# A change to a kernel

A Trainium2 kernel in raw Bass. Each change is traced through the code before it is run; then its result is given, and at the end why.

## The inputs

From the reference program:

~~~python
D_MODEL = 1024
BATCH = 1
SEQ = 256
DEPTH = 1
DEC_BATCH = 8
DEC_SEQ = 8
PAST_LEN = 2048
PAGE_SIZE = 128
DN_HEADS = 8
DN_DK = 128
DN_DV = 128
DN_CONV = 4
DN_CHUNK = 64
GM_WIDTH = 1024
GM_GROUPS = 8
GM_CHUNK = 128
N_EXPERTS = 32
TOP_K = 4
D_EXPERT = 1024
SWIGLU_LIMIT = 7.0
SWIGLU_ALPHA = 1.702
MOE_BLOCK = 128
PLE_DIM = 256
EPS = 1e-6
QK_W = DN_HEADS * DN_DK
V_W = DN_HEADS * DN_DV
QKV_W = 2 * QK_W + V_W
IN_SIZES = (QKV_W, DN_HEADS, DN_HEADS, V_W, GM_WIDTH, GM_WIDTH, D_MODEL, D_MODEL)
IN_COLS = sum(IN_SIZES)
kernel_name = 'hybrid_gdn_chunkmlp_moe_step'
~~~

The reference program's inputs, by name, type and shape:

~~~text
x_prompt: float32 [1, 256, 1024]
x_sample: float32 [8, 8, 1024]
state_delta: float32 [1, 8, 8, 128, 128]
state_conv: float32 [1, 8, 3, 3072]
p_prompt: float32 [1, 1, 256, 256]
p_sample: float32 [1, 8, 8, 256]
norm1_g: float32 [1, 1024]
w_in: float32 [1, 1024, 8208]
conv_w: float32 [1, 4, 3072]
a_log: float32 [1, 8]
dt_bias: float32 [1, 8]
dn_norm_g: float32 [1, 128]
w_proj_a: float32 [1, 1024, 1024]
gm_ln_g: float32 [1, 1024]
gm_ln_b: float32 [1, 1024]
gm_ws: float32 [1, 8, 128, 128]
gm_bs: float32 [1, 8, 128]
w_proj_b: float32 [1, 1024, 1024]
w_out: float32 [1, 1024, 1024]
norm2_g: float32 [1, 1024]
router_w: float32 [1, 1024, 32]
router_b: float32 [1, 32]
moe_w1: float32 [1, 32, 1024, 2048]
moe_b1: float32 [1, 32, 2048]
moe_w2: float32 [1, 32, 1024, 1024]
moe_b2: float32 [1, 32, 1024]
norm3_g: float32 [1, 1024]
ple_w: float32 [1, 256, 1024]
ple_gate_w: float32 [1, 1024, 1024]
final_norm_g: float32 [1024]
~~~

## The kernel

This version passes the check below. Parts that the changes do not touch are left out, as marked.

~~~python
from contextlib import ExitStack
import numpy as np
import concourse.bass as bass
from concourse import mybir
F32 = mybir.dt.float32
BF16 = mybir.dt.bfloat16
I32 = mybir.dt.int32
U32 = mybir.dt.uint32
ALU = mybir.AluOpType
ACT = mybir.ActivationFunctionType
AX = mybir.AxisListType
P = 128
D = 1024
KD = D // P
SEQ, DB, DS = 256, 8, 8
TOK = SEQ + DB * DS
TILES = ((0, 128), (128, 128), (256, 64))
# ... lines 18 to 22 left out
NE, TOPK = 32, 4
SLOTS = 64
MAXB = NE + TOK * TOPK // SLOTS
PLE = 256
EPS = 1e-6
LIMIT, ALPHA = 7.0, 1.702
# ... lines 29 to 60 left out
def hybrid_layer(nc, t):
    ctx = ExitStack()
    with ctx:
        sems = {}
        def sem(name):
            if name not in sems:
                sems[name] = ctx.enter_context(nc.semaphore(name))
            return sems[name]
        arena_words = 53000
        arena = ctx.enter_context(nc.sbuf_tensor("arena", [P, arena_words], F32))
# ... lines 71 to 89 left out
        x_at = region(3 * D)
# ... lines 91 to 97 left out
        def cst(name, rows=P, cols=None):
            at, n = CONST[name]
            return arena[0:rows, cst_at + at:cst_at + at + (n if cols is None else cols)]
        ident = cst("ident")
        slots = [view(a, KD, 512) for a in slot_at]
# ... lines 103 to 135 left out
        GR, S, S0x = [heads(big_at + i * 1024) for i in range(3)]
# ... lines 137 to 183 left out
        def moe(*dims):
            n = int(np.prod(dims))
            if mo[0] < big_at and mo[0] + n > v_at:
                mo[0] = big_at
            v = view(mo[0], *dims) if len(dims) > 1 else arena[:, mo[0]:mo[0] + n]
            mo[0] += n
            assert mo[0] <= small_at
            return v
        h2T = moe(KD, TOK)
        h2 = moe(3, D)
        rw = moe(KD, NE)
        rbias = moe(NE)
        b12 = moe(D + 2 * D)
        b12c = arena[:, v_at:v_at + 3 * D // 2].bitcast(BF16)
        b12s = arena[:, v_at + 3 * D // 2:v_at + 3 * D].bitcast(BF16)
# ... lines 199 to 204 left out
        mask = moe(3, NE)
        gmat = moe(3, NE)
        pos = moe(3, NE)
        etmp = moe(3, NE)
        chosen = moe(3 * TOPK * NE)
        chosen_g = moe(3 * TOPK * NE)
        logitT = moe(TOK)
        posT = moe(TOK)
        gmT = moe(TOK)
        cnt = moe(16)
        Eb = moe(SLOTS)
        Eb3 = moe(SLOTS // 2).bitcast(BF16)
        Eb3f = moe(SLOTS)
        posb = moe(3, SLOTS)
# ... lines 219 to 227 stand in the diff
        g_sb, u_sb, s_sb, a_sb = moe(512), moe(512), moe(512), moe(512)
        actT = moe(4, P)
        y_sb = moe(512)
        fng = view(slot_at[uslot3], D)
# ... lines 232 to 243 stand in the diff
            return ps[:, b:b + 2, :].rearrange("p a (h c) -> p (a h) c", c=P)[:, :, 0:n]
        G01, G23, G45 = (lambda n=P: pair(2, n)), (lambda n=P: pair(4, n)), (lambda n=P: pair(6, n))
        def blocks64(bank):
            return ps[:, bank, :].rearrange("p (h c) -> p h c", c=HB)
# ... lines 248 to 278 left out
        before = [len([c for c in range(NCH) if c % FRONT_SLOTS == s]) for s in range(6)]
        uslot = [(u + 2) % 6 for u in range(6)]
        class Chain:
# ... lines 282 to 286 left out
            def wait(self):
                self.eng.wait_ge(self.s, self.n)
            def link(self, ins):
                self(ins)
                self.wait()
        block = ctx.enter_context(nc.Block())
        @block.sync
        def _(sp):
            sp.dma_start(x[:, 0:2, :], t["x_prompt"][0].rearrange("(a p) d -> p a d", p=P)).then_inc(sem("x_in"), 16)
            sp.dma_start(x[0:64, 2, :], t["x_sample"].rearrange("b s d -> (b s) d")).then_inc(sem("x_in"), 16)
            sp.dma_start(arena[:, cst_at:cst_at + NCONST], t["consts"]).then_inc(sem("consts_in"), 16)
# ... lines 298 to 303 left out
            for c in range(FRONT_SLOTS):
                sp.dma_start(slots[c], chunk_src[c]).then_inc(landed[c], 16)
# ... lines 306 to 309 left out
            def chunk(c):
                sp.wait_ge(proj_done, free_at[c - FRONT_SLOTS])
                sp.dma_start(slots[c % FRONT_SLOTS], chunk_src[c]).then_inc(landed[c % FRONT_SLOTS], 16)
# ... lines 313 to 316 left out
            for h in range(H):
# ... lines 318 to 328 left out
                sp.dma_start(lng, t["gm_ln_g"].broadcast_to([P, D])).then_inc(sem("mlp_in"), 16)
                sp.dma_start(lnb, t["gm_ln_b"].broadcast_to([P, D])).then_inc(sem("mlp_in"), 16)
# ... lines 331 to 336 left out
            sp.dma_start(b12[0:NE, 0:2 * D], t["moe_b1"][0]).then_inc(sem("router_in"), 16)
            sp.dma_start(b12[0:NE, 2 * D:3 * D], t["moe_b2"][0]).then_inc(sem("router_in"), 16)
# ... lines 339 to 370 left out
            nb = sp.value_load(tab[0:1, 96 + NE - 1:96 + NE], min_val=1, max_val=MAXB)
            for c in range(2):
                sp.wait_ge(used[uslot[c]], nb)
                sp.dma_start(slots[uslot[c]], wg[:, :, c * 512:(c + 1) * 512]).then_inc(landed[uslot[c]], 16)
            sp.wait_ge(used[uslot[2]], nb)
            sp.dma_start(slots[uslot[2]].rearrange("p k n -> p (k n)")[:, 0:2048].rearrange("p (k n) -> p k n", k=2),
                         t["ple_w"][0].rearrange("(k p) n -> p k n", p=P)).then_inc(landed[uslot[2]], 16)
            sp.wait_ge(used[uslot[3]], nb)
            sp.dma_start(ptok[:, 0:2, :], t["p_prompt"][0, 0].rearrange("(a p) d -> p a d", p=P)).then_inc(sem("ple_in"), 16)
            sp.dma_start(ptok[0:64, 2, :], t["p_sample"][0].rearrange("b s d -> (b s) d")).then_inc(sem("ple_in"), 16)
            sp.dma_start(fng, t["final_norm_g"].rearrange("(a d) -> a d", a=1).broadcast_to([P, D])).then_inc(sem("ple_in"), 16)
# ... lines 382 to 388 left out
        def _(pool):
# ... lines 390 to 466 left out
            part0, part1 = b12s[0:NE, :], b12c[0:NE, :]
            link = lambda ins, n: (ins.then_inc(sem("bias_chain"), 1), pool.wait_ge(sem("bias_chain"), n))
            link(pool.tensor_copy(part0, b12[0:NE, :]), 1)
            link(pool.tensor_tensor(b12[0:NE, :], b12[0:NE, :], part0, ALU.subtract), 2)
            link(pool.tensor_copy(part1, b12[0:NE, :]), 3)
            pool.dma_start(b12s[32:64, :], part1).then_inc(sem("bias_moved"), 16)
            link(pool.tensor_tensor(b12[0:NE, :], b12[0:NE, :], part1, ALU.subtract), 4)
# ... lines 474 to 479 stand in the diff
                return pe.matmul(out, lhsT, rhs, start=first, stop=last, skip_group_check=True)
            pe.wait_ge(sem("consts_in"), 16)
            pe.wait_ge(sem("rows_loaded"), 16 * 6)
            pe.transpose(pj[1][:, 0:121], rows_in[0:121, :], ident[0:121, 0:121]).then_inc(sem("rows_turned"), 1)
            for g in range(6):
                for i in range(4):
                    f = 4 * g + i
                    m = pe.transpose(ps[:, 2 + g, 24 * i:24 * i + 24], sc_rows[0:24, f * P:(f + 1) * P], ident[0:24, 0:24])
# ... lines 488 to 504 left out
            def rows(n, c, tt, lhs, ks=range(KD)):
# ... lines 506 to 520 left out
            for n in range(FT):
                features(n, n // 4, n % 4, hT)
                m = n - 3
                if 0 <= m < 2 * H:
# ... lines 525 to 529 left out
                    mm(ps[:, 2 + m % 6, 0:TOK], cst("ones"), sq[m % 2], True, True).then_inc(sem("sumsq_done"), 1)
# ... lines 531 to 543 left out
            def fill(halves=2):
                for _ in range(halves):
                    n, part = divmod(filled[0], 2)
# ... lines 547 to 719 left out
            for i in range(8):
                features(N_YB + i, C_PB + i // 4, i % 4, uT)
            pe.wait_ge(sem("merged"), KD)
# ... lines 723 to 736 stand in the diff
                for tt, (t0, tn) in enumerate(TILES[:2]):
                    m = pe.transpose(h2T_bank(k)[:, t0:t0 + tn], h2[0:tn, tt, k * P:(k + 1) * P], ident)
                m.then_inc(sem("hT_done"), 1)
# ... lines 740 to 743 left out
            for k in range(KD):
                m = pe.transpose(ps[:, 6, 64 * k:64 * k + 64], h2[0:64, 2, k * P:(k + 1) * P], ident[0:64, 0:64])
# ... lines 746 to 749 left out
            m.then_inc(sem("logits_done"), 1)
            pe.wait_ge(sem("logitT_ready"), 1)
# ... lines 752 to 794 stand in the diff
            nb = pe.value_load(tab[0:1, 96 + NE - 1:96 + NE], min_val=1, max_val=MAXB)
# ... lines 796 to 829 stand in the diff
                for u in range(4, 6):
                    s = uslot[u]
                    w = slots[s].rearrange("p k n -> p (k n)").rearrange("p (k n) -> p k n", k=4)
                    pe.wait_ge(landed[s], e * 16 + 16 * (before[s] + 1))
# ... lines 834 to 867 stand in the diff
                tt = min(n // 2, 2)
                t0, tn = TILES[tt]
                for k in range(kn):
                    if tt < 2:
                        m = mm(ps[:, bank, :], lhsT[:, k, t0:t0 + tn], weights(k, n % 2), k == 0, k == kn - 1)
                    else:
                        for g in range(2):
                            m = mm(ps[64 * g:64 * g + 64, bank, :], lhsT[:, k, t0:t0 + tn], weights(k, g), k == 0, k == kn - 1)
                return m
            def turn_h3(ks):
                pe.wait_ge(sem("xn_ready"), 9)
                for k in ks:
                    if k >= 3:
                        odd = (k - 3) % 2
                        pe.wait_ge(sem(("hT_ready", "hT_odd_ready")[odd]), KD + odd + (k - 3) // 2 + 1)
                    for tt, (t0, tn) in enumerate(TILES):
# ... lines 884 to 893 stand in the diff
            pe.wait_ge(sem("hT_ready"), KD + KD // 2)
            pe.wait_ge(sem("hT_odd_ready"), KD + 1 + KD // 2)
            for half in range(2):
                pe.wait_ge(landed[uslot[half]], 16 * (before[uslot[half]] + NE + 1))
# ... lines 898 to 904 stand in the diff
            ACTF = nc.scalar.activation
            def rms(tt, squares):
                tn = TILES[tt][1]
                ch.link(ACTF(squares[0:tn], x[0:tn, tt, :], ACT.Square, accum_out=ssq[0:tn, tt:tt + 1]))
                ACTF(rstd[0:tn, tt:tt + 1], ssq[0:tn, tt:tt + 1], ACT.Sqrt, bias=eps_col[0:tn], scale=1.0 / D).then_inc(sem("rms_ready"), 1)
# ... lines 910 to 915 left out
            for k in range(0, KD, 2):
                act.wait_ge(sem("hT_done"), k + 1)
                ACTF(hT[:, k, :], pj[k % 2][:, 0:TOK], ACT.Copy, scale=g1[:, k:k + 1]).then_inc(sem("hT_ready"), 1)
            def silu_part(n):
# ... lines 920 to 922 left out
                ACTF(sg[n % 2][:, 0:CW], cv[n % 2][:, 0:CW], ACT.Sigmoid).then_inc(sem("sig_done"), 1)
            act.wait_ge(sem("pool_zeroed"), 3)
            for n in range(FT):
# ... lines 926 to 931 left out
                ACTF(zpad[n % 3][:, 3:3 + SEQ], pj[n % 2][:, 0:SEQ], ACT.Copy).then_inc(bank_free[n % 2], 1)
# ... lines 933 to 935 left out
                if 0 <= m < 2 * H:
                    act.wait_ge(sem("sumsq_done"), m + 1)
                    ACTF(rs[:, m, :], ps[:, 2 + m % 6, 0:TOK], ACT.Copy).then_inc(sem("ln_done"), 1)
# ... lines 939 to 948 left out
            def keep(halves=2):
                for _ in range(halves):
                    n, part = divmod(left[0], 2)
# ... lines 952 to 955 left out
                    if N_V <= n < N_MA:
# ... lines 957 to 961 left out
                        else:
                            for g in range(2):
                                c0 = 512 * half + 256 * g
                                m = ACTF(vtok[0:64, 2, c0:c0 + 256], pj[n % 2][64 * g:64 * g + 64, 0:256], ACT.Copy)
                        m.then_inc(bank_free[n % 2], 1)
                    else:
                        dst = gateT if n < N_U else uT if n < N_V else maT if n < N_MB else mbT
                        i = (n - N_GATE) % 8 if n < N_V else (n - N_MA) % 8
                        ACTF(dst[:, i, :], pj[n % 2][:, 0:TOK], ACT.Copy).then_inc(bank_free[n % 2], 1)
            ch(ACTF(rs, rs, ACT.Ln, bias=cst("eps")))
            keep()
            ch.wait()
            ACTF(rs[:, 0:H], rs[:, 0:H], ACT.Exp, bias=cst("qscale"), scale=-0.5).then_inc(sem("rs_ready"), 1)
# ... lines 975 to 982 left out
            for tt, (t0, tn) in enumerate(TILES):
# ... lines 984 to 999 left out
                for lev in range(LEVELS[tt]):
                    i = L0 + lev
                    if lev == 6:
# ... lines 1003 to 1006 left out
                        ACTF(Wd[64:128], blocks64(6)[64:128], ACT.Copy).then_inc(sem("W_ready"), 1)
                    elif lev:
                        act.wait_ge(sem("W_done"), i + 1)
                        ACTF(Wd[0:tn], blocks64(6)[0:tn], ACT.Copy).then_inc(sem("W_ready"), 1)
# ... lines 1011 to 1014 left out
                if tt < 2:
                    act.wait_ge(sem("r_done"), tt + 1)
                    ACTF(r[0:tn], G45()[0:tn], ACT.Copy).then_inc(sem("r_ready"), 1)
# ... lines 1018 to 1026 left out
                ACTF(W[0:tn], G01()[0:tn], ACT.Copy).then_inc(sem("u_ready"), 1)
                keep(4)
                act.wait_ge(sem("sumsq_done"), 2 * H + tt + 1)
                ACTF(rT[:, :, 0:tn], G01(tn), ACT.Ln, bias=cst("eps"), scale=1.0 / P).then_inc(sem("ln_done"), 1)
# ... lines 1031 to 1043 left out
            ACTF(sgm, gateT, ACT.Sigmoid).then_inc(sem("branch_sig_ready"), 1)
            spread_u(3)
            keep()
            ACTF(maT, maT, ACT.Sigmoid).then_inc(sem("branch_sig_ready"), 1)
# ... lines 1048 to 1053 left out
            ACTF(mbT, mbT, ACT.Sigmoid).then_inc(sem("branch_sig_ready"), 1)
# ... lines 1055 to 1057 left out
            ACTF(mrs, mvar, ACT.Sqrt, bias=cst("eps"), scale=1.0 / D).then_inc(sem("ln_std_ready"), 1)
            def turned(ks):
                for k in ks:
                    act.wait_ge(sem("hT_done"), KD + k // 2 * 2 + 2)
                    ACTF(h2T[:, k, 0:SEQ], h2T_bank(k), ACT.Copy, scale=g2[:, k:k + 1]).then_inc(sem("hT_ready"), 1)
            for tt in range(3):
# ... lines 1064 to 1066 left out
                rms(tt, h2[:, tt, :])
            turned((4, 5))
            act.wait_ge(sem("top_ready"), 1)
# ... lines 1070 to 1077 stand in the diff
                act.wait_ge(sem("glu_gate_ready"), b + 1)
# ... lines 1079 to 1094 stand in the diff
                ACTF(h3T[:, k, :], ps[:, H3_BANKS[k % 3], 0:TOK], ACT.Copy, scale=g3[:, k:k + 1]).then_inc(sem("hT_ready"), 1)
            for n in range(5):
# ... lines 1097 to 1103 stand in the diff
                    rms(tt, h2[:, tt, :])
        @block.vector
        def _(dve):
            ch = Chain(dve, sem("dve_chain"))
            TT, TS, STT = dve.tensor_tensor, dve.tensor_scalar, dve.scalar_tensor_tensor
            def over_heads(ap, rows, n):
                return ap.rearrange("p (a c) -> p a c", a=1).broadcast_to([rows, H, n])
# ... lines 1111 to 1114 left out
            def normalise(k, tt, dst):
# ... lines 1116 to 1118 left out
                TS(dst[0:tn, tt, :], x[0:tn, tt, :], rstd[0:tn, tt:tt + 1], None, ALU.mult).then_inc(sem("xn_ready"), 1)
# ... lines 1120 to 1125 left out
            for k in range(1, KD, 2):
                dve.wait_ge(sem("hT_done"), k + 1)
                TS(hT[:, k, :], pj[k % 2][:, 0:TOK], g1[:, k:k + 1], None, ALU.mult).then_inc(sem("hT_odd_ready"), 1)
# ... lines 1129 to 1139 left out
            for n in range(FT):
# ... lines 1141 to 1148 left out
                STT(a, z[:, TAPS - 1:TAPS - 1 + CW], g_conv[:, TAPS - 1, n:n + 1], a, ALU.mult, ALU.add).then_inc(sem("conv_done"), 1)
# ... lines 1150 to 1158 left out
            ch.wait()
# ... lines 1160 to 1182 left out
            TT(dcol, gce[:, :, 8:16], gce[:, :, 0:8], ALU.subtract).then_inc(sem("gce_ready"), 1)
            for tt, (t0, tn) in enumerate(TILES):
                L0 = sum(LEVELS[:tt])
                tri = cst("tri8" if tt == 2 else "tri", tn, tn)
# ... lines 1187 to 1216 left out
                for lev in range(LEVELS[tt]):
                    i = L0 + lev
                    last = lev == LEVELS[tt] - 1
                    if lev == 0:
                        dve.wait_ge(sem("Al_ready"), masks_before(tt) + 1)
                        dve.wait_ge(sem("W_done"), i + 1)
                        TT(XTd[0:tn], over_heads(cst("ident64", tn), tn, HB), Al[0][0:tn], ALU.subtract).then_inc(sem("XT_ready"), 1)
                        TT(Xd[0:tn], over_heads(cst("ident64", tn), tn, HB), blocks64(6)[0:tn], ALU.subtract).then_inc(sem("X_ready"), 1)
# ... lines 1225 to 1263 left out
                dve.nop().then_inc(sem("o_ready"), 1)
# ... lines 1265 to 1281 left out
            for h in range(H):
# ... lines 1283 to 1286 left out
                bank = [6, 4][h % 2]
                TT(S0[h % 4].rearrange("p b v -> p (b v)"), S0[h % 4].rearrange("p b v -> p (b v)"),
                   ps[:, bank:bank + 2, :].rearrange("p a c -> p (a c)"), ALU.add).then_inc(sem("S0_new"), 1)
# ... lines 1290 to 1300 left out
            for tt, (t0, tn) in enumerate(TILES):
                TS(vtok[0:tn, tt, :], vtok[0:tn, tt, :], msum[0:tn, tt:tt + 1], None, ALU.subtract).then_inc(sem("vc_ready"), 1)
            def norm_v(tt):
# ... lines 1304 to 1310 left out
                TT(vtok[0:tn, tt, :], vtok[0:tn, tt, :], lnb[0:tn], ALU.add).then_inc(sem("vnorm_ready"), 1)
# ... lines 1312 to 1318 left out
            TT(WT, G01(), over_heads(cst("tri"), P, P), ALU.mult).then_inc(sem("WT_ready"), 1)
            TT(WT8[0:64], G23(64)[0:64], over_heads(cst("tri8", 64, 64), 64, 64), ALU.mult).then_inc(sem("WT_ready"), 1)
# ... lines 1321 to 1341 left out
            for i in range(8):
# ... lines 1343 to 1351 left out
                TT(mixT[:, i, :], mixT[:, i, :], tmp, ALU.add).then_inc(sem("merged"), 1)
# ... lines 1353 to 1355 left out
            for half in range(2):
                for tt, (t0, tn) in enumerate(TILES):
                    n = N_WO + 3 * half + tt
                    dve.wait_ge(proj_done, n + 1)
                    if tt < 2:
                        xa = x[:, tt, 512 * half:512 * half + 512]
                        TT(xa, xa, pj[n % 2], ALU.add).then_inc(bank_free[n % 2], 1)
                    else:
# ... lines 1364 to 1366 left out
                        TT(xa, xa, pj[n % 2][0:64, 0:256], ALU.add).then_inc(bank_free[n % 2], 1)
                    if half and tt < 2:
                        normalise(2, tt, h2)
            def turned(ks):
                for k in ks:
                    dve.wait_ge(sem("hT_done"), KD + k // 2 * 2 + 2)
                    TS(h2T[:, k, 0:SEQ], h2T_bank(k), g2[:, k:k + 1], None, ALU.mult).then_inc(sem("hT_odd_ready"), 1)
            turned((2, 3, 6))
            normalise(2, 2, h2)
            turned((7,))
# ... lines 1377 to 1386 stand in the diff
            dve.wait_ge(sem("router_in"), 16 * 4)
            ex = cst("expert")
            dve.wait_ge(sem("logits_done"), 1)
            dve.tensor_copy(logitT[0:NE], ps[0:NE, 7, 0:TOK]).then_inc(sem("logitT_ready"), 1)
            dve.wait_ge(sem("logits_done"), 2)
            ch.wait()
            ch(TT(logit[0:64, 2, :], ps[0:64, 6, 2 * NE:3 * NE], rbias[0:64], ALU.add))
# ... lines 1394 to 1397 left out
            ch.wait()
            TT(gates[:, :, 0:TOPK], top8[:, :, 0:TOPK], top8[:, :, 0:1].broadcast_to([P, 3, TOPK]), ALU.subtract).then_inc(sem("top_ready"), 1)
            for tt in range(3):
                ch(dve.max_index(idx8[:, tt, :].bitcast(U32), top8[:, tt, :], logit[:, tt, :]))
            ch.wait()
# ... lines 1403 to 1407 left out
            dve.tensor_reduce(mask, choices(chosen).rearrange("p t k e -> p t e k"), AX.X, ALU.add).then_inc(sem("mask_ready"), 1)
            dve.wait_ge(sem("gexp_ready"), 1)
            ch.link(dve.tensor_reduce(gsum.rearrange("p (t a) -> p t a", a=1), gates[:, :, 0:TOPK], AX.X, ALU.add))
            ch.link(dve.reciprocal(gsum, gsum))
            ch.link(TT(gates[:, :, 0:TOPK], gates[:, :, 0:TOPK], gsum.rearrange("p (t a) -> p t a", a=1).broadcast_to([P, 3, TOPK]), ALU.mult))
            ch.link(TT(choices(chosen_g), choices(chosen),
                       gates[:, :, 0:TOPK].rearrange("p t (k e) -> p t k e", e=1).broadcast_to([P, 3, TOPK, NE]), ALU.mult))
            ch.link(dve.tensor_reduce(gmat, choices(chosen_g).rearrange("p t k e -> p t e k"), AX.X, ALU.add))
# ... lines 1416 to 1434 stand in the diff
            ch.link(STT(Eb[q], cst("block", NE), cnt[q, 6:7], Eb3f[q], ALU.is_ge, ALU.mult))
            for i in range(3):
                m = dve.tensor_copy(Eb3[32 * i:32 * i + 32, :], Eb[q])
                ch(m)
            ch.wait()
# ... lines 1440 to 1462 stand in the diff
                for tt, (t0, tn) in enumerate(TILES):
# ... lines 1464 to 1488 stand in the diff
                dve.wait_ge(sem("hT_done"), 2 * KD + 1 + k + 1)
                TS(h3T[:, k, :], ps[:, H3_BANKS[k % 3], 0:TOK], g3[:, k:k + 1], None, ALU.mult).then_inc(sem("hT_odd_ready"), 1)
            for n in range(5):
                tt = min(n // 2, 2)
                tn = TILES[tt][1]
                dve.wait_ge(sem("ple_sig_ready"), n + 1)
                dve.wait_ge(sem("ple_done"), n + 1)
                s_ = [g_sb, u_sb][n % 2]
                ch.link(TT(s_, s_, ps[:, PLE_BANKS[n], :], ALU.mult))
                if tt < 2:
                    xa = x[:, tt, 512 * (n % 2):512 * (n % 2) + 512]
                    TT(xa, xa, s_, ALU.add).then_inc(sem("ple_added"), 1)
                else:
# ... lines 1502 to 1504 left out
                    TT(xb, xb, ple_moved, ALU.add).then_inc(sem("ple_added"), 1)
# ... lines 1506 to 1531 left out
~~~

## The check

Each version is built for the chip and then run in the instruction-level simulator with its race detector on. The run must end, and the outputs must be finite and agree with the reference within bounds. A version can fail by a data race, a semaphore race, a deadlock, NaN or inf, wrong values, a read of memory that it has not written, or a refusal by the build. The simulator fills memory that was never written with NaN and refuses most reads of bytes that still belong to an earlier tile.

## Change 1, to the kernel above

~~~diff
--- before.py
+++ after.py
@@ -219,9 +219,10 @@
         gateb = moe(3, SLOTS)
         tabf = moe(160)
         tab = moe(160).bitcast(I32)
-        Psel = moe(3, SLOTS)
+        Psel1 = moe(3, SLOTS)
+        Psel = moe(3, SLOTS // 2).bitcast(BF16)
         Pg = moe(3, P)
-        PgT = moe(3 * P)
+        PgT = moe(TOK)
         xsel = moe(512)
         xselT = moe(KD, SLOTS)
         Ebc = moe(SLOTS // 2).bitcast(BF16)
@@ -232,12 +233,20 @@
         ptok = view(slot_at[uslot3] + D, 3, PLE)
         pT = moe(2, TOK)
         h3T = h2T
-        LAST_BANKS = (6, 0, 2)
-        P_BANKS = (5, 3)
-        PLE_BANKS = (4, 5, 6, 7, 2)
-        H3_BANKS = (0, 1, 3)
+        GATE_B, TURN_B, UP_B = 5, 6, 7
+        P_BANKS = (5, 6)
+        PLE_BANKS = (5, 6, 7, 0, 1)
+        H3_BANKS = (2, 3, 4)
+        GATE_BANKS = (2, 3)
+        part_words = D // 2
+        h2_parts = arena[:, x_at:x_at + 6 * part_words].bitcast(BF16).rearrange("p (t i d) -> p t i d", t=2, i=3)
+        sample_parts = [b12[:, i * part_words:(i + 1) * part_words].bitcast(BF16) for i in range(3)]
         ple_moved = y_sb[0:64]
         assert mo[0] <= small_at, (mo[0], small_at)
+        def part_of(tt, i):
+            if tt < 2:
+                return h2_parts[:, tt, i, :]
+            return sample_parts[(0, 2, 1)[i]][0:64, :]
         ps = ctx.enter_context(nc.psum_tensor("ps", [P, 8, 512], F32))
         pj = [ps[:, 0, :], ps[:, 1, :]]
         def pair(b, n=P):
@@ -474,6 +483,11 @@
             pool.wait_ge(sem("bias_moved"), 16)
             link(pool.tensor_copy(part1, b12[0:NE, :]), 5)
             pool.dma_start(b12s[64:96, :], part1).then_inc(sem("bias_moved"), 16)
+            pool.wait_ge(sem("sel_done"), 1)
+            for i in range(2):
+                for tt, (t0, tn) in enumerate(TILES):
+                    pool.wait_ge(sem("part_ready"), 3 * i + tt + 1)
+                    pool.tensor_tensor(h2[0:tn, tt, :], h2[0:tn, tt, :], part_of(tt, i)[0:tn], ALU.subtract).then_inc(sem("bias_chain"), 1)
         @block.tensor
         def _(pe):
             def mm(out, lhsT, rhs, first, last):
@@ -723,14 +737,20 @@
             for half in range(2):
                 for tt in range(3):
                     rows(N_WO + 3 * half + tt, C_WO + half, tt, mixT)
-            def select(value, tiles=(0, 1, 2)):
-                pe.wait_ge(sem("psel_ready"), value)
-                for tt in tiles:
-                    tn = TILES[tt][1]
+            def select_first():
+                pe.wait_ge(sem("psel_ready"), 1)
+                for tt, (t0, tn) in enumerate(TILES):
                     for g in range(2):
-                        m = mm(ps[64 * g:64 * g + 64, 3, :], Psel[0:tn, tt, :], h2[0:tn, tt, 512 * g:512 * g + 512], tt == 0, tt == 2)
-                if tt == 2:
-                    m.then_inc(sem("sel_done"), 1)
+                        m = mm(ps[64 * g:64 * g + 64, TURN_B, :], Psel1[0:tn, tt, :], h2[0:tn, tt, 512 * g:512 * g + 512], tt == 0, tt == 2)
+                m.then_inc(sem("sel_done"), 1)
+            def select(value):
+                pe.wait_ge(sem("psel_ready"), value * 2 - 1)
+                rows = [(Psel[:, tt, :], h2_parts[:, tt, i, :]) for tt in range(2) for i in range(3)]
+                rows += [(Psel[:, 2, :], sample_parts[0]), (Psel[0:64, 2, :], sample_parts[1][0:64, :])]
+                for i, (pick, part) in enumerate(rows):
+                    for g in range(2):
+                        m = mm(ps[64 * g:64 * g + 64, TURN_B, :], pick, part[:, 512 * g:512 * g + 512], i == 0, i == len(rows) - 1)
+                m.then_inc(sem("sel_done"), 1)
             pe.wait_ge(sem("xn_ready"), 5)
             pe.wait_ge(sem("router_in"), 16 * 4)
             for k in range(KD):
@@ -752,43 +772,47 @@
             for tt, (t0, tn) in enumerate(TILES):
                 m = pe.transpose(ps[0:tn, 6, NE * tt:NE * tt + NE], logitT[0:NE, t0:t0 + tn], ident[0:NE, 0:NE])
             m.then_inc(sem("logits_done"), 1)
+            for tt in range(2):
+                for g in range(2):
+                    mm(ps[:, 2 * tt + g, :], ident, x[:, tt, 512 * g:512 * g + 512], True, True)
+            for g in range(2):
+                mm(ps[64 * g:64 * g + 64, 4, :], ident[0:64, 0:64], x[0:64, 2, 512 * g:512 * g + 512], True, True)
             pe.wait_ge(sem("mask_ready"), 1)
             for tt, (t0, tn) in enumerate(TILES):
                 for s in range(tt + 1):
                     lhs = cst("before", tn, tn) if s == tt else cst("ones", P, tn)
-                    m = mm(ps[0:tn, 3, NE * tt:NE * tt + NE], lhs, mask[0:TILES[s][1], s, :], s == 0, s == tt)
-            for tt, (t0, tn) in enumerate(TILES):
-                m = mm(ps[0:NE, 4, 0:1], mask[0:tn, tt, :], cst("ones", tn, 1), tt == 0, tt == 2)
+                    m = mm(ps[0:tn, 5, NE * tt:NE * tt + NE], lhs, mask[0:TILES[s][1], s, :], s == 0, s == tt)
+            for tt, (t0, tn) in enumerate(TILES):
+                m = mm(ps[0:NE, 5, 400:401], mask[0:tn, tt, :], cst("ones", tn, 1), tt == 0, tt == 2)
             m.then_inc(sem("rank_done"), 1)
             pe.wait_ge(sem("blocks_ready"), 1)
-            mm(ps[0:NE, 4, 8:9], cst("tri", NE, NE), cnt[0:NE, 4:5], True, True).then_inc(sem("through_done"), 1)
+            mm(ps[0:NE, 5, 408:409], cst("tri", NE, NE), cnt[0:NE, 4:5], True, True).then_inc(sem("through_done"), 1)
             pe.wait_ge(sem("rank_ready"), 3)
             for tt, (t0, tn) in enumerate(TILES):
                 pe.transpose(ps[0:NE, 5, t0:t0 + tn], pos[0:tn, tt, :], ident[0:tn, 0:tn])
-                m = pe.transpose(ps[0:NE, 6, t0:t0 + tn], gmat[0:tn, tt, :], ident[0:tn, 0:tn])
+                m = pe.transpose(ps[0:NE, 7, t0:t0 + tn], gmat[0:tn, tt, :], ident[0:tn, 0:tn])
             m.then_inc(sem("rankT_done"), 1)
-            select(1, (0,))
+            select_first()
             pe.wait_ge(sem("E_ready"), 1)
             pe.wait_ge(sem("rankT_ready"), 2)
             for tt, (t0, tn) in enumerate(TILES):
                 mm(ps[0:tn, 7, SLOTS * tt:SLOTS * tt + SLOTS], posT[0:NE, t0:t0 + tn], Eb[0:NE, :], True, True)
                 mm(ps[0:tn, 7, 256 + SLOTS * tt:256 + SLOTS * tt + SLOTS], gmT[0:NE, t0:t0 + tn], Eb[0:NE, :], True, True)
-            mm(ps[0:1, 4, 128:192], cst("eid", NE), Eb[0:NE, :], True, True)
-            mm(ps[0:1, 4, 192:224], cnt[0:NE, 5:6], ident[0:NE, 0:NE], True, True).then_inc(sem("perblock_done"), 1)
-            select(1, (1, 2))
+            mm(ps[0:1, 5, 320:384], cst("eid", NE), Eb[0:NE, :], True, True)
+            mm(ps[0:1, 5, 416:448], cnt[0:NE, 5:6], ident[0:NE, 0:NE], True, True).then_inc(sem("perblock_done"), 1)
             def turn_rows(value):
                 pe.wait_ge(sem("xsel_ready"), value)
                 for j in range(4):
-                    m = pe.transpose(ps[:, 5, P * j:P * j + P], xsel[:, P * j:P * j + P], ident)
+                    m = pe.transpose(ps[:, TURN_B, P * j:P * j + P], xsel[:, P * j:P * j + P], ident)
                 m.then_inc(sem("xT_done"), 1)
-            def combine(tt, y_value, free_value):
-                t0, tn = TILES[tt]
-                if tt == 0:
-                    pe.wait_ge(sem("ysb_ready"), y_value)
-                    pe.wait_ge(sem("pgT_ready"), y_value)
-                pe.wait_ge(sem("comb_free"), free_value)
+            def combine(ready):
+                pe.wait_ge(sem("ysb_ready"), ready)
+                pe.wait_ge(sem("pgT_ready"), ready)
+                for tt in range(2):
+                    for g in range(2):
+                        mm(ps[:, 2 * tt + g, :], PgT[64 * g:64 * g + 64, P * tt:P * tt + P], y_sb[64 * g:64 * g + 64, :], False, True)
                 for g in range(2):
-                    m = mm(ps[:, 6 + g, :], PgT[64 * g:64 * g + 64, t0:t0 + P], y_sb[64 * g:64 * g + 64, :], True, True)
+                    m = mm(ps[64 * g:64 * g + 64, 4, :], PgT[64 * g:64 * g + 64, 2 * P:TOK], y_sb[64 * g:64 * g + 64, :], False, True)
                 m.then_inc(sem("comb_done"), 1)
             turn_rows(1)
             pe.wait_ge(sem("tables_ready"), 1)
@@ -796,34 +820,35 @@
             pe.nop().then_inc(sem("pgT_done"), 1)
             pe.wait_ge(sem("bias_moved"), 32)
             pe.wait_ge(sem("bias_chain"), 5)
+            block_expert = pe.alloc_register("block_expert")
+            pe.reg_mov(block_expert, 0)
             with pe.Fori(0, nb) as b:
-                e = pe.value_load(tab[0:1, bass.ds(b, 1)], min_val=0, max_val=NE - 1)
-                hid_free = sem("hid_free")
-                pe.wait_ge(hid_free, b + 1)
+                e = pe.snap(block_expert, min_val=0, max_val=NE - 1)
                 pe.wait_ge(sem("xselT_ready"), b + 1)
                 for u in range(4):
                     s = uslot[u]
                     w = slots[s].rearrange("p k n -> p (k n)").rearrange("p (k n) -> p k n", k=2)
                     pe.wait_ge(landed[s], e * 16 + 16 * (before[s] + 1))
-                    for kk in range(2):
-                        k = 2 * u + kk
-                        for part in range(2):
+                    for part, bank in enumerate((GATE_B, UP_B)):
+                        if u == 0 and part == 1:
+                            pe.wait_ge(sem("ysb_ready"), b + 1)
+                        for kk in range(2):
+                            k = 2 * u + kk
                             for g in range(2):
                                 c0 = 1024 * part + 512 * g
-                                m = mm(ps[64 * g:64 * g + 64, part, :], xselT[:, k, :], w[:, kk, c0:c0 + 512], k == 0, False)
+                                m = mm(ps[64 * g:64 * g + 64, bank, :], xselT[:, k, :], w[:, kk, c0:c0 + 512], k == 0, False)
                     m.then_inc(used[s], 1)
-                    if u < 3:
-                        combine(u, b + 1, b * 3 + u + 1)
                 pe.wait_ge(sem("ebc_ready"), b + 1)
-                for part in range(2):
+                for part, bank in enumerate((GATE_B, UP_B)):
                     for g in range(2):
                         c0 = 1024 * part + 512 * g
-                        m = mm(ps[64 * g:64 * g + 64, part, :], Ebc[0:96, :], b12s[0:96, c0:c0 + 512], False, True)
+                        m = mm(ps[64 * g:64 * g + 64, bank, :], Ebc[0:96, :], b12s[0:96, c0:c0 + 512], False, True)
                 m.then_inc(sem("hid_done"), 1)
+                combine(b + 1)
                 select(b + 2)
                 pe.wait_ge(sem("act_ready"), b + 1)
                 for j in range(4):
-                    m = pe.transpose(ps[:, 4, P * j:P * j + P], a_sb[:, P * j:P * j + P], ident)
+                    m = pe.transpose(ps[:, GATE_B, P * j:P * j + P], a_sb[:, P * j:P * j + P], ident)
                 m.then_inc(sem("actT_done"), 1)
                 turn_rows(b + 2)
                 pe.wait_ge(sem("actT_ready"), b + 1)
@@ -834,34 +859,25 @@
                     for kk in range(4):
                         k = 4 * (u - 4) + kk
                         for g in range(2):
-                            m = mm(ps[64 * g:64 * g + 64, 2, :], actT[:, k % 4, 64 * (k // 4):64 * (k // 4) + 64],
+                            m = mm(ps[64 * g:64 * g + 64, UP_B, :], actT[:, k % 4, 64 * (k // 4):64 * (k // 4) + 64],
                                    w[:, kk, 512 * g:512 * g + 512], k == 0, False)
                     m.then_inc(used[s], 1)
+                pe.reg_load(block_expert, tab[0:1, bass.ds(b + 1, 1)])
                 for g in range(2):
                     c0 = 2048 + 512 * g
-                    m = mm(ps[64 * g:64 * g + 64, 2, :], Ebc[0:96, :], b12s[0:96, c0:c0 + 512], False, True)
+                    m = mm(ps[64 * g:64 * g + 64, UP_B, :], Ebc[0:96, :], b12s[0:96, c0:c0 + 512], False, True)
                 m.then_inc(sem("y_done"), 1)
+                pe.wait_ge(sem("xselT_ready"), b + 2)
                 pe.wait_ge(sem("pg_ready"), b + 1)
                 for tt, (t0, tn) in enumerate(TILES):
-                    m = pe.transpose(ps[:, 4, t0:t0 + tn], Pg[0:tn, tt, :], ident[0:tn, 0:tn])
+                    m = pe.transpose(ps[:, TURN_B, t0:t0 + tn], Pg[0:tn, tt, :], ident[0:tn, 0:tn])
                 m.then_inc(sem("pgT_done"), 1)
+            combine(nb + 1)
             pe.wait_ge(sem("ple_in"), 48)
-            pe.wait_ge(sem("xselT_ready"), nb + 1)
-            pe.wait_ge(sem("xsel_ready"), nb + 1)
             for k in range(2):
                 for tt, (t0, tn) in enumerate(TILES):
                     m = pe.transpose(ps[:, P_BANKS[k], t0:t0 + tn], ptok[0:tn, tt, k * P:(k + 1) * P], ident[0:tn, 0:tn])
             m.then_inc(sem("pT_done"), 1)
-            pe.wait_ge(sem("ysb_ready"), nb + 1)
-            pe.wait_ge(sem("pgT_ready"), nb + 1)
-            for tt, (t0, tn) in enumerate(TILES):
-                if tt < 2:
-                    pe.wait_ge(sem(("comb_free", "hid_free")[tt]), (nb * 3 + 1, nb + 1)[tt])
-                else:
-                    pe.wait_ge(sem("pT_ready"), 2)
-                for g in range(2):
-                    m = mm(ps[:, LAST_BANKS[tt] + g, :], PgT[64 * g:64 * g + 64, t0:t0 + P], y_sb[64 * g:64 * g + 64, :], True, True)
-                m.then_inc(sem("comb_done"), 1)
             pe.wait_ge(landed[uslot[2]], 16 * (before[uslot[2]] + NE + 1))
             wp = slots[uslot[2]].rearrange("p k n -> p (k n)")[:, 0:2048].rearrange("p (k n) -> p k n", k=2)
             def ple_products(n, bank, lhsT, weights, kn):
@@ -884,10 +900,11 @@
                         m = pe.transpose(ps[:, H3_BANKS[k % 3], t0:t0 + tn], h2[0:tn, tt, k * P:(k + 1) * P], ident[0:tn, 0:tn])
                     m.then_inc(sem("hT_done"), 1)
             for n in range(5):
-                if n == 2:
-                    pe.wait_ge(sem("comb_free"), nb * 3 + 2)
+                if n == 0:
+                    pe.wait_ge(sem("pT_ready"), 2)
+                elif n == 3:
+                    pe.wait_ge(sem("x_summed"), 1)
                 elif n == 4:
-                    pe.wait_ge(sem("comb_free"), nb * 3 + 4)
                     turn_h3(range(3))
                 ple_products(n, PLE_BANKS[n], pT, lambda k, g: wp[:, k, 512 * g:512 * g + 512], 2).then_inc(sem("ple_done"), 1)
             turn_h3(range(3, KD))
@@ -898,7 +915,7 @@
             for n in range(5):
                 if n >= 2:
                     pe.wait_ge(sem("ple_sig_ready"), n - 1)
-                ple_products(n, n % 2, h3T, lambda k, g: slots[uslot[g]][:, k, :], KD).then_inc(sem("ple_done"), 1)
+                ple_products(n, GATE_BANKS[n % 2], h3T, lambda k, g: slots[uslot[g]][:, k, :], KD).then_inc(sem("ple_done"), 1)
         @block.scalar
         def _(act):
             ch = Chain(act, sem("act_chain"))
@@ -1070,8 +1087,15 @@
             ACTF(gates[:, :, 0:TOPK], gates[:, :, 0:TOPK], ACT.Exp).then_inc(sem("gexp_ready"), 1)
             def rows_out(value):
                 act.wait_ge(sem("sel_done"), value)
-                ACTF(xsel, ps[:, 3, :], ACT.Copy).then_inc(sem("xsel_ready"), 1)
+                ACTF(xsel, ps[:, TURN_B, :], ACT.Copy).then_inc(sem("xsel_ready"), 1)
             rows_out(1)
+            act.wait_ge(sem("bias_chain"), 5)
+            for tt, (t0, tn) in enumerate(TILES):
+                ACTF(part_of(tt, 0), h2[0:tn, tt, :], ACT.Copy).then_inc(sem("part_ready"), 1)
+            for i in range(2):
+                for tt, (t0, tn) in enumerate(TILES):
+                    act.wait_ge(sem("bias_chain"), 5 + 3 * i + tt + 1)
+                    ACTF(part_of(tt, i + 1), h2[0:tn, tt, :], ACT.Copy).then_inc(sem("part_ready"), 1)
             act.wait_ge(sem("tables_ready"), 1)
             nb = act.value_load(tab[0:1, 96 + NE - 1:96 + NE], min_val=1, max_val=MAXB)
             with act.Fori(0, nb) as b:
@@ -1079,16 +1103,16 @@
                 ACTF(s_sb, g_sb, ACT.Sigmoid, scale=ALPHA).then_inc(sem("glu_sig_ready"), 1)
                 rows_out(b + 2)
                 act.wait_ge(sem("actT_done"), b + 1)
-                ACTF(actT.rearrange("p j c -> p (j c)"), ps[:, 4, :], ACT.Copy).then_inc(sem("actT_ready"), 1)
+                ACTF(actT.rearrange("p j c -> p (j c)"), ps[:, GATE_B, :], ACT.Copy).then_inc(sem("actT_ready"), 1)
                 act.wait_ge(sem("y_done"), b + 1)
-                ACTF(y_sb, ps[:, 2, :], ACT.Copy).then_inc(sem("ysb_ready"), 1)
+                ACTF(y_sb, ps[:, UP_B, :], ACT.Copy).then_inc(sem("ysb_ready"), 1)
                 act.wait_ge(sem("pgT_done"), b + 2)
-                ACTF(PgT[:, 0:TOK], ps[:, 4, 0:TOK], ACT.Copy).then_inc(sem("pgT_ready"), 1)
+                ACTF(PgT, ps[:, TURN_B, 0:TOK], ACT.Copy).then_inc(sem("pgT_ready"), 1)
             act.wait_ge(sem("pT_done"), 1)
             for k in range(2):
                 ACTF(pT[:, k, :], ps[:, P_BANKS[k], 0:TOK], ACT.Copy).then_inc(sem("pT_ready"), 1)
             for tt in range(3):
-                act.wait_ge(sem("comb_free"), nb * 3 + 2 + tt)
+                act.wait_ge(sem("x_summed"), tt + 1)
                 rms(tt, h2[:, tt, :])
             for k in range(0, KD, 2):
                 act.wait_ge(sem("hT_done"), 2 * KD + 1 + k + 1)
@@ -1097,7 +1121,7 @@
                 act.wait_ge(sem("ple_done"), 5 + n + 1)
                 if n >= 2:
                     act.wait_ge(sem("ple_added"), n - 1)
-                ACTF([g_sb, u_sb][n % 2], ps[:, n % 2, :], ACT.Sigmoid).then_inc(sem("ple_sig_ready"), 1)
+                ACTF([g_sb, u_sb][n % 2], ps[:, GATE_BANKS[n % 2], :], ACT.Sigmoid).then_inc(sem("ple_sig_ready"), 1)
                 if n % 2 or n == 4:
                     tt = n // 2
                     act.wait_ge(sem("ple_added"), n + 1)
@@ -1377,10 +1401,13 @@
             dve.wait_ge(sem("hT_done"), 2 * KD + 1)
             TT(h2T[:, :, SEQ:TOK], ps[:, 6, :].rearrange("p (k s) -> p k s", k=KD),
                g2.rearrange("p (k a) -> p k a", a=1).broadcast_to([P, KD, DB * DS]), ALU.mult).then_inc(sem("hT_odd_ready"), 1)
-            def pick(column):
-                for tt, (t0, tn) in enumerate(TILES):
+            def pick(column, value):
+                for tt, (t0, tn) in reversed(list(enumerate(TILES))):
                     m = TS(Psel[0:tn, tt, :], cst("slot", tn, SLOTS), column(tt, tn), None, ALU.is_equal)
-                m.then_inc(sem("psel_ready"), 1)
+                    if tt == 2:
+                        m.then_inc(sem("psel_ready"), 1)
+                dve.wait_ge(sem("psel_ready"), value)
+                dve.tensor_copy(Psel[64:128, 2, :], Psel[0:64, 2, :]).then_inc(sem("psel_ready"), 1)
             ch(dve.memset(logit[:, 2, :], 0.0))
             dve.memset(y_sb, 0.0).then_inc(sem("ysb_ready"), 1)
             dve.memset(PgT, 0.0).then_inc(sem("pgT_ready"), 1)
@@ -1416,19 +1443,21 @@
             dve.wait_ge(sem("mask_ready"), 1)
             dve.wait_ge(sem("rank_done"), 1)
             q = slice(0, NE)
-            ch.link(dve.tensor_copy(cnt[q, 8:9], ps[q, 4, 0:1]))
+            ch.link(dve.tensor_copy(cnt[q, 8:9], ps[q, 5, 400:401]))
             ch.link(TS(cnt[q, 0:4], cst("thr", NE), cnt[q, 8:9], None, ALU.is_lt))
             ch.link(dve.tensor_reduce(cnt[q, 9:10], cnt[q, 0:4], AX.X, ALU.add))
             TS(cnt[q, 4:5], cnt[q, 9:10], 1.0, None, ALU.add).then_inc(sem("blocks_ready"), 1)
             for tt, (t0, tn) in enumerate(TILES):
                 R = slice(0, tn)
                 ch.link(TS(etmp[R, tt, :], mask[R, tt, :], -FAR, FAR, ALU.mult, ALU.add))
-                TT(pos[R, tt, :], etmp[R, tt, :], ps[R, 3, NE * tt:NE * tt + NE], ALU.add).then_inc(sem("rank_ready"), 1)
+                TT(pos[R, tt, :], etmp[R, tt, :], ps[R, 5, NE * tt:NE * tt + NE], ALU.add).then_inc(sem("rank_ready"), 1)
             dve.wait_ge(sem("rank_ready"), 3)
-            pick(lambda tt, tn: pos[0:tn, tt, 0:1])
+            for tt, (t0, tn) in enumerate(TILES):
+                m = TS(Psel1[0:tn, tt, :], cst("slot", tn, SLOTS), pos[0:tn, tt, 0:1], None, ALU.is_equal)
+            m.then_inc(sem("psel_ready"), 1)
             dve.wait_ge(sem("through_done"), 1)
             dve.wait_ge(sem("blocks_ready"), 1)
-            ch.link(dve.tensor_copy(cnt[q, 5:6], ps[q, 4, 8:9]))
+            ch.link(dve.tensor_copy(cnt[q, 5:6], ps[q, 5, 408:409]))
             ch.link(TT(cnt[q, 6:7], cnt[q, 5:6], cnt[q, 4:5], ALU.subtract))
             ch.link(TS(cnt[q, 7:8], cnt[q, 6:7], float(SLOTS), None, ALU.mult))
             ch.link(TS(Eb3f[q], cst("block", NE), cnt[q, 5:6], None, ALU.is_lt))
@@ -1440,23 +1469,24 @@
             dve.nop().then_inc(sem("E_ready"), 1)
             dve.wait_ge(sem("rankT_done"), 1)
             TS(posT[q], ps[q, 5, 0:TOK], cnt[q, 7:8], None, ALU.add).then_inc(sem("rankT_ready"), 1)
-            dve.tensor_copy(gmT[q], ps[q, 6, 0:TOK]).then_inc(sem("rankT_ready"), 1)
+            dve.tensor_copy(gmT[q], ps[q, 7, 0:TOK]).then_inc(sem("rankT_ready"), 1)
             dve.wait_ge(sem("perblock_done"), 1)
             for tt, (t0, tn) in enumerate(TILES):
                 R = slice(0, tn)
                 ch(STT(posb[R, tt, :], cst("block", tn), -float(SLOTS), ps[R, 7, SLOTS * tt:SLOTS * tt + SLOTS], ALU.mult, ALU.add))
                 ch(dve.tensor_copy(gateb[R, tt, :], ps[R, 7, 256 + SLOTS * tt:256 + SLOTS * tt + SLOTS]))
-            ch(dve.tensor_copy(tab[0:1, 0:64], ps[0:1, 4, 128:192]))
-            ch.link(dve.tensor_copy(tab[0:1, 96:128], ps[0:1, 4, 192:224]))
+            ch(dve.tensor_copy(tab[0:1, 0:64], ps[0:1, 5, 320:384]))
+            ch.link(dve.tensor_copy(tab[0:1, 96:128], ps[0:1, 5, 416:448]))
             dve.nop().then_inc(sem("tables_ready"), 1)
-            dve.nop().then_inc(sem("hid_free"), 1)
-            dve.nop().then_inc(sem("comb_free"), 1)
             nb = dve.value_load(tab[0:1, 96 + NE - 1:96 + NE], min_val=1, max_val=MAXB)
             def rows_turned(value):
                 dve.wait_ge(sem("xT_done"), value)
-                TT(xselT.rearrange("p (g j) s -> p g j s", g=2), ps[:, 5, :].rearrange("p (j g s) -> p g j s", j=4, g=2),
+                TT(xselT.rearrange("p (g j) s -> p g j s", g=2), ps[:, TURN_B, :].rearrange("p (j g s) -> p g j s", j=4, g=2),
                    g2.rearrange("p (g j a) -> p g j a", g=2, a=1).broadcast_to([P, 2, 4, SLOTS]), ALU.mult).then_inc(sem("xselT_ready"), 1)
             rows_turned(1)
+            dve.wait_ge(sem("part_ready"), 6)
+            ch.link(dve.tensor_copy(sample_parts[0][64:128, :], sample_parts[2][0:64, :]))
+            dve.wait_ge(sem("part_ready"), 9)
             with dve.Fori(0, nb) as b:
                 dve.wait_ge(sem("pgT_done"), b + 1)
                 dve.tensor_copy(Ebc[0:96, :], Eb3[0:96, bass.ds(b, 1)].broadcast_to([96, SLOTS])).then_inc(sem("ebc_ready"), 1)
@@ -1464,25 +1494,22 @@
                     m = TS(Pg[0:tn, tt, :], cst("slot", tn), posb[0:tn, tt, bass.ds(b, 1)], gateb[0:tn, tt, bass.ds(b, 1)], ALU.is_equal, ALU.mult)
                 m.then_inc(sem("pg_ready"), 1)
                 dve.wait_ge(sem("sel_done"), b + 1)
-                pick(lambda tt, tn: posb[0:tn, tt, bass.ds(b + 1, 1)])
-                for tt, (t0, tn) in enumerate(TILES):
-                    dve.wait_ge(sem("comb_done"), b * 3 + tt + 1)
-                    dve.wait_ge(sem("comb_free"), b * 3 + 1)
-                    TT(x[0:tn, tt, :], x[0:tn, tt, :], ps[0:tn, 6:8, :].rearrange("p a c -> p (a c)"), ALU.add).then_inc(sem("comb_free"), 1)
+                pick(lambda tt, tn: posb[0:tn, tt, bass.ds(b + 1, 1)], b * 2 + 2)
                 dve.wait_ge(sem("hid_done"), b + 1)
-                TS(g_sb, ps[:, 0, :], LIMIT, None, ALU.min).then_inc(sem("glu_gate_ready"), 1)
-                TS(u_sb, ps[:, 1, :], LIMIT, -LIMIT, ALU.min, ALU.max).then_inc(sem("hid_free"), 1)
-                dve.wait_ge(sem("hid_free"), b + 2)
+                TS(g_sb, ps[:, GATE_B, :], LIMIT, None, ALU.min).then_inc(sem("glu_gate_ready"), 1)
+                TS(u_sb, ps[:, UP_B, :], LIMIT, -LIMIT, ALU.min, ALU.max).then_inc(sem("glu_up_ready"), 1)
+                dve.wait_ge(sem("glu_up_ready"), b * 2 + 1)
                 STT(u_sb, u_sb, 1.0, g_sb, ALU.add, ALU.mult).then_inc(sem("glu_up_ready"), 1)
-                dve.wait_ge(sem("glu_up_ready"), b + 1)
+                dve.wait_ge(sem("glu_up_ready"), b * 2 + 2)
                 dve.wait_ge(sem("glu_sig_ready"), b + 1)
                 TT(a_sb, u_sb, s_sb, ALU.mult).then_inc(sem("act_ready"), 1)
                 rows_turned(b + 2)
-            for tt, (t0, tn) in enumerate(TILES):
-                dve.wait_ge(sem("comb_done"), nb * 3 + tt + 1)
-                dve.wait_ge(sem("comb_free"), nb * 3 + 1)
-                b0 = LAST_BANKS[tt]
-                TT(x[0:tn, tt, :], x[0:tn, tt, :], ps[0:tn, b0:b0 + 2, :].rearrange("p a c -> p (a c)"), ALU.add).then_inc(sem("comb_free"), 1)
+            dve.wait_ge(sem("comb_done"), nb + 1)
+            for tt in range(2):
+                dve.tensor_copy(x[:, tt, :], ps[:, 2 * tt:2 * tt + 2, :].rearrange("p a c -> p (a c)")).then_inc(sem("x_summed"), 1)
+            ch(dve.tensor_copy(x[0:64, 2, 0:512], ps[0:64, 4, :]))
+            dve.tensor_copy(x[0:64, 2, 512:1024], ps[64:128, 4, :]).then_inc(sem("x_summed"), 1)
+            ch.wait()
             for tt in range(3):
                 normalise(3, tt, h2)
             for k in range(1, KD, 2):
~~~

### Trace

1. Hunks in order.
- 219: adds fp32 `Psel1`; `Psel` becomes bf16; `PgT` shrinks to `TOK`.
- 232: `GATE_B, TURN_B, UP_B = 5, 6, 7`; banks renumbered; `h2_parts` aliases `x_at`; `sample_parts` aliases `b12`.
- 474: Pool subtracts parts from `h2`, waits on `sel_done` and `part_ready`, increments `bias_chain`.
- 723: `select_first` (fp32) and `select` (eight bf16 products) into bank 6.
- 752: `x` is seeded into banks 0 to 4; routing scratch moves to banks 5 and 7; `combine` accumulates with `first=False`.
- 796 to 834: expert index in a register; `hid_free` and `comb_free` waits go; banks 5, 7, 6.
- 884, 898: PLE waits use `pT_ready` and `x_summed`; `GATE_BANKS`.
- 1070 to 1097: ACT writes the parts; bank renames.
- 1377 to 1464: `pick` increments twice; DVE copies banks 0 to 4 back to `x`.

2. Seeding matmuls, placed after `logits_done` 2. Are banks 0 to 4 still being read? DVE's `logitT` copy follows `turned((7,))` in its FIFO queue, and PE waits `logitT_ready`. ACT's `turned((4, 5))` would be covered by PE waits in lines 740 to 743, which are left out. No later matmul writes banks 0 to 4 with `first=True` until after the final `combine`.

3. `h2_parts` overwrites `x`. 6 × 512 = 3072 words equals `region(3 * D)`, and t=2, i=3 gives d=1024 bf16. ACT's first part write follows `rows_out(1)`, which waits `sel_done` 1. That increment is on the last matmul of `select_first`, issued after the seeding matmuls. The Trainium skill, "TensorE: Matmul & The Clock Gate", states matmuls complete in program order, so the reads of `x` are finished. `x` is rewritten only after `comb_done >= nb + 1`, which follows the last `select`. Closed.

4. Part chain. ACT waits `bias_chain` 5, so the fp32 `b12` is spent before `sample_parts` is written. Part 0 gives `part_ready` 1 to 3. Pool i=0 waits 1, 2, 3 and raises `bias_chain` to 6, 7, 8. ACT waits 6, 7, 8 and gives 4 to 6. Pool waits 4 to 6 and gives 9 to 11. ACT gives 7 to 9. DVE waits 6 before copying `sample_parts[2][0:64]` (part 1) to partitions 64:128 of `sample_parts[0]`, then waits 9. `Psel[64:128, 2]` is the copy in `pick`. Every operand of `select` is written before `psel_ready` 3.

5. PE's `wait_ge(bias_chain, 5)` now has later increments 6 to 11. These depend on `part_ready`, which depends on ACT's own wait for 5, so value 5 has one source. `psel_ready`: 1 from `Psel1`; trip 0 gives 2, waits 2, gives 3, and `select(2)` waits 3; trip b waits 2b+3. `glu_up_ready` goes 2b+1 then 2b+2. Counts agree.

6. Bank 5 in routing. Ranks sit in columns 0:96 and counts in column 400. Both groups end before `rank_done`. DVE copies column 400, then:
`TS(cnt[q, 4:5], ...).then_inc(sem("blocks_ready"), 1)`
followed by the loop
`TT(pos[R, tt, :], etmp[R, tt, :], ps[R, 5, NE * tt:NE * tt + NE], ALU.add).then_inc(sem("rank_ready"), 1)`.
PE does:
`pe.wait_ge(sem("blocks_ready"), 1)`
`mm(ps[0:NE, 5, 408:409], ...).then_inc(sem("through_done"), 1)`.
Does anything order this write against DVE's three reads? The matmul waits only for `blocks_ready`, which precedes the reads; PE's `rank_ready` wait comes after the matmul. DVE's `wait_ge(through_done, 1)` comes after the reads. The write covers partitions 0:32 of bank 5; the reads cover partitions 0:128, 0:128 and 0:64 of bank 5, so all include quadrant 0. Before the change the write was in bank 4 and the reads in bank 3. The Trainium skill, "PSUM — Partial Sum Buffer", states that two engines on one bank and quadrant collide even on disjoint columns. This is an unordered PSUM bank conflict, on printed lines, before the expert loop.

7. Bank 5, next users. PE waits `rank_ready` 3 and transposes `pos` into `ps[0:NE, 5, 0:320]`. DVE, after its own `rank_ready` 3, writes `Psel1`, waits `through_done`, then reads `ps[q, 5, 408:409]`. The transposes do not wait for that read, and DVE waits `rankT_done` only later. Columns 0:320 and 408 are disjoint, but bank and quadrant 0 match. Earlier these were banks 5 and 4. A second conflict of the same kind.

8. Per-block products. `ps[0:1, 5, 320:384]` and `416:448` follow `E_ready` and `rankT_ready` 2, which come after DVE's reads of column 408, bank 5 columns 0:320 and bank 7. DVE reads them after `perblock_done`. Ordered.

9. Bank 6. `select_first` waits `psel_ready` 1, after DVE's logit reads. Each trip: `select` → `sel_done` → ACT copy → `xsel_ready` → `turn_rows` → `xT_done` → DVE → `xselT_ready` b+2 → `Pg` transposes → `pgT_done` → ACT → `pgT_ready`, which the next `combine` waits for ahead of `select`. At the end, `combine(nb + 1)` guards the `pT` transposes into banks 5 and 6. The cycle holds.

10. Banks 5 and 7 in the loop. Trip 0 follows `tables_ready`. Gate writes on trip b follow PE's `actT_ready` wait of the previous trip. Up writes wait `ysb_ready` b+1 (memset gives 1). The `a_sb` transposes into bank 5 wait `act_ready`, after DVE's reads of 5 and 7; the down products follow those. This replaces `hid_free`.

11. `combine`. ACT overwrites `y_sb` after `y_done` and `PgT` after `pgT_done`, both issued after `combine(b + 1)`. Row tiles g=0 and g=1 go to different banks for tt<2; in bank 4 they write partitions 0:64 and 64:128, separate quadrants. Written bits: seeds set them, and the g=1 seed in bank 4 clears only quadrants 2 and 3. Trip 0 adds zeros from the memsets. Sums are consistent.

12. Register. `reg_mov` 0 gives expert 0 for block 0; `cnt[:, 4]` adds 1.0, so each expert owns at least one block. `reg_load` index b+1 is at most `MAXB` = 32 + 20 = 52, inside `tab[0:64]`. Legality of these calls: the Trainium skill does not say.

13. Tail. PLE n=0 (bank 5) waits `pT_ready` 2; n=3 (bank 0) waits `x_summed` 1, the copy of banks 0 and 1, which also covers n=4 in bank 1. `turn_h3` waits `xn_ready` 9, after all copies from banks 2 to 4. Gate banks 2 and 3 follow the `hT_ready` and `hT_odd_ready` waits. In order.

14. Weighing. Semaphore counts, aliases and the loop's bank rotation close. Steps 6 and 7 leave TensorE writes and VectorE reads on bank 5, quadrant 0, with no semaphore between them on any schedule. Step 6 is met first: the `through_done` matmul against the `pos` reads. The columns differ, so the finding rests on the detector judging by bank. The forecast is a data race as a PSUM bank conflict.

Verdict before the run: it fails with a data race (chance of passing: 22 in 100).

### Result

The version failed with a data race.

~~~text
PsumBankConflict: PSUM bank conflict (core 0): DVE READ(ps) and the earlier PE WRITE(ps) both use PSUM bank 5, partitions 0-31, and nothing orders them: the earlier instruction is PE instruction #1758 and engine DVE is only synchronized with PE instructions through #1757.
Prior Instruction I-2801 :  PE Matmult wait:S[blocks_ready]>=1 out=[dt.float32@ps_set+2968:[[4096, 32], [1, 1]]] in=[dt.float32@arena_set+40402:[[53000, 32], [1, 1]], dt.float32@arena_set+24832:[[53000, 32], [1, 32]]] start_tensor_calc=True stop_tensor_calc=True tile_size=(32, 32) tile_position=(0, 0)  update:S[through_done]++1
Current Instruction I-4641 : DVE TensorTensor wait:S[dve_chain]>=148 out=[dt.float32@arena_set+38478:[[53000, 128], [1, 32]]] in=[dt.float32@arena_set+38574:[[53000, 128], [1, 32]], dt.float32@ps_set+2560:[[4096, 128], [1, 32]]] op=AluOpType.add  update:S[rank_ready]++1
~~~

## Trying a fix

Step 6 found it: PE #1758 is the `through_done` product in bank 5, and DVE I-4641 a `pos` read. A repair must also close step 7. Bank 6, with `select_first` held behind `E_ready`, serves both without delaying the product.

~~~diff
--- before.py
+++ after.py
@@ -787,5 +787,5 @@
             m.then_inc(sem("rank_done"), 1)
             pe.wait_ge(sem("blocks_ready"), 1)
-            mm(ps[0:NE, 5, 408:409], cst("tri", NE, NE), cnt[0:NE, 4:5], True, True).then_inc(sem("through_done"), 1)
+            mm(ps[0:NE, TURN_B, 408:409], cst("tri", NE, NE), cnt[0:NE, 4:5], True, True).then_inc(sem("through_done"), 1)
             pe.wait_ge(sem("rank_ready"), 3)
             for tt, (t0, tn) in enumerate(TILES):
@@ -793,6 +793,6 @@
                 m = pe.transpose(ps[0:NE, 7, t0:t0 + tn], gmat[0:tn, tt, :], ident[0:tn, 0:tn])
             m.then_inc(sem("rankT_done"), 1)
+            pe.wait_ge(sem("E_ready"), 1)
             select_first()
-            pe.wait_ge(sem("E_ready"), 1)
             pe.wait_ge(sem("rankT_ready"), 2)
             for tt, (t0, tn) in enumerate(TILES):
@@ -1458,5 +1458,5 @@
             dve.wait_ge(sem("through_done"), 1)
             dve.wait_ge(sem("blocks_ready"), 1)
-            ch.link(dve.tensor_copy(cnt[q, 5:6], ps[q, 5, 408:409]))
+            ch.link(dve.tensor_copy(cnt[q, 5:6], ps[q, TURN_B, 408:409]))
             ch.link(TT(cnt[q, 6:7], cnt[q, 5:6], cnt[q, 4:5], ALU.subtract))
             ch.link(TS(cnt[q, 7:8], cnt[q, 6:7], float(SLOTS), None, ALU.mult))
~~~

DVE finishes its logit reads of bank 6 before `mask_ready`, so the product finds the bank idle. The `pos` and `gmat` transposes use banks 5 and 7 only. `E_ready` follows the linked copy of column 408, and DVE reaches it without `sel_done` or `rankT_done`, so no cycle arises. No count changes. The remaining risk is a later fault that the early stop hid, in the parts, the register load or the tail; their printed counts close. Chance of passing: 77 in 100.

The patched version ran through, but was refused by a rule of the check.

~~~text
loaded_wait: it waits on a semaphore against a value that is loaded from memory and that nothing bounds; a chip waits for ever on a negative one: load it with value_load(min_val=, max_val=), which asserts them, or wait against max(value, 0): ['PE_tmp_2857', 'PE_tmp_2943']
~~~

### A second try, on top of the first

The run completed, so the bank fault of the first try is gone; another fault now shows. The rule names two PE values used in waits against memory that nothing bounds. In the printed PE code, `e` is `pe.snap(block_expert, min_val=0, max_val=NE - 1)`, refilled by `pe.reg_load(block_expert, tab[0:1, bass.ds(b + 1, 1)])`; `landed[s]` is awaited at `e * 16 + 16 * (before[s] + 1)`. `PE_tmp_2857` and `PE_tmp_2943` are likely registers computed for those waits. The range given to `snap` does not assert the loaded word, and change 1 set this off by replacing a `value_load` with the same range. A repair can assert 0 to `NE - 1` on every trip before the waits. `value_load` at the loop's head does so; the three register lines then serve nothing. Other printed loads, those of `nb`, already use it.

~~~diff
--- before.py
+++ after.py
@@ -821,8 +821,6 @@
             pe.wait_ge(sem("bias_moved"), 32)
             pe.wait_ge(sem("bias_chain"), 5)
-            block_expert = pe.alloc_register("block_expert")
-            pe.reg_mov(block_expert, 0)
             with pe.Fori(0, nb) as b:
-                e = pe.snap(block_expert, min_val=0, max_val=NE - 1)
+                e = pe.value_load(tab[0:1, bass.ds(b, 1)], min_val=0, max_val=NE - 1)
                 pe.wait_ge(sem("xselT_ready"), b + 1)
                 for u in range(4):
@@ -863,5 +861,4 @@
                                    w[:, kk, 512 * g:512 * g + 512], k == 0, False)
                     m.then_inc(used[s], 1)
-                pe.reg_load(block_expert, tab[0:1, bass.ds(b + 1, 1)])
                 for g in range(2):
                     c0 = 2048 + 512 * g
~~~

`value_load` asserts the bounds, and the line is the one that passed before change 1. PE has waited `tables_ready` before the loop, and no printed line rewrites `tab` afterwards, so entry b is written and stable; entry 0 is expert 0, as `reg_mov` gave. Only the load ahead of the trip is given up; banks, parts and counts stay. The previous version already ran through, so the remaining risk is another rule of the check reported after this one. Chance of passing: 94 in 100.

The patched version passed the check.

The result confirms the patched version: the run ended, the outputs agreed and the bounds rule was met; it was not run on a chip. Both faults are cured, although no run tested the three bank edits without one another. For the second fault, no run showed a loaded word outside 0 to `NE - 1`: with words in that range each wait has the same value as before, and the last patch adds the asserted bound and moves the load to the head of the trip. Given up are `select_first` ahead of `E_ready` and, in change 1, the register that loaded the next expert one trip early. The bank rotation, the parts and the accumulation in PSUM stay.

## Why change 1 failed

The deciding rule is in the Trainium skill, "PSUM — Partial Sum Buffer": two engines must not use one bank and quadrant unordered, even on disjoint columns. Before the change, the rank reads were in bank 3 and the `through_done` write in bank 4, so no semaphore between them was needed.

The second fault falls under the check's own rule: a loaded value in a wait must be bounded, by `value_load` with its range or by waiting against `max(value, 0)`. Before the change, `value_load` asserted it on each trip.

On a chip (not run), an overlap in time would raise `PSUM_COLLISION` and could give wrong `pos` values.

The trace in hindsight. Step 6 decided the first result, and its pair is the one reported. That result also settles step 14's doubt: the detector judges by bank and quadrant, although the columns are disjoint.

Step 7's second conflict was never reported, since the first stopped the run. The patched version lacks it: the read of column 408 is in bank 6, and `select_first` waits for `E_ready`.

Step 12 left the register calls open. The build took them, but the check refused the wait that used their value. The step had bounded the index into `tab`, while the rule asks about the word loaded from it.

Step 2 rested on left-out PE waits, and step 13 on the partly unprinted `xn_ready` count.

To carry over. When a change renumbers PSUM banks and packs several scratch results into one bank, list every TensorE write and every VectorE or ScalarE access to that bank and quadrant, and find an order, by one semaphore or a chain of them, between each two accesses from different engines. Disjoint columns do not separate them. When a change replaces a load whose value feeds a wait, check that the new load still asserts the bounds or that the wait clamps the value at 0.
